# A change to a kernel

A Trainium2 kernel in raw Bass. Each change is traced through the code before it is run; then its result is given, and at the end why.

## The inputs

From the reference program:

~~~python
D_MODEL = 1024
BATCH = 1
SEQ = 256
DEPTH = 4
N_MIXERS = 3
HEAD_DIM = 64
RMS_EPS = 1e-6
SWA_Q_HEADS = D_MODEL // HEAD_DIM
SWA_KV_HEADS = SWA_Q_HEADS // 4
SWA_WINDOW = 128
ROPE_THETA = 150000.0
GLA_HEADS = 4
GLA_DK = D_MODEL // 2
GLA_DV = D_MODEL
GLA_RANK = 16
GLA_TAU = 16.0
GLA_CHUNK = 64
FOX_HEADS = D_MODEL // HEAD_DIM
FOX_BLOCK = 128
D_FF = -(-8 * D_MODEL // (3 * 256)) * 256
DEPTH_2 = 1
MIX_WIDTH = D_MODEL
WIDTH_A = MIX_WIDTH // 2
WIDTH_B = MIX_WIDTH - WIDTH_A
N_HEADS_A = WIDTH_A // HEAD_DIM
DIFF_V_DIM = 2 * HEAD_DIM
N_HEADS_B = WIDTH_B // DIFF_V_DIM
DILATED_PATTERNS = ((128, 1), (512, 4), (2048, 16))
D_FF_2 = 2816
CONV_WIDTH = 3
NUM_BUCKETS = 32
MAX_DISTANCE = 2048
N_BIAS_HEADS = N_HEADS_A + N_HEADS_B
Q_BLOCK = 128
EPS = 1e-6
NEG = -1e30
PROJ_WIDTH = 3 * WIDTH_A + 2 * N_HEADS_B * 2 * HEAD_DIM + WIDTH_B
_drawn_inputs = setup_inputs
def setup_inputs(seed=0):
    out = dict(first_inputs(seed))
    for name, value in second_inputs(seed + 1).items():
        if name != "x":
            out[name + "_2"] = value
    return out
def setup_inputs(seed=0):
    import zlib
    import numpy as np
    out = dict(_drawn_inputs(seed))
    spreads = {}
    factors = {'swa_sinks': 8.0,
     'gla_b_gate': 5.493,
     'gla_head_norm': 4.97,
     'q_norm_a_2': 8.0,
     'k_norm_a_2': 8.0,
     'q_norm_b_2': 6.807,
     'k_norm_b_2': 6.977,
     'lambda_q1_2': 3.159,
     'lambda_k1_2': 2.955,
     'lambda_q2_2': 16.102,
     'lambda_k2_2': 13.156,
     'conv_b_2': 5.098}
    for name, (base, spread) in spreads.items():
        noise = np.random.default_rng([zlib.crc32(name.encode()), seed]).standard_normal(out[name].shape)
        drawn = base * np.exp(spread * noise) if base else spread * noise
        out[name] = __import__('jax').numpy.asarray(drawn.astype(out[name].dtype))
    for name, factor in factors.items():
        out[name] = (out[name] * factor).astype(out[name].dtype)
    return out
~~~

## The kernel

This version passes the check below. Parts that the changes do not touch are left out, as marked.

~~~python
# ... lines 1 to 4 stand in the diff
from concourse import mybir
F32 = mybir.dt.float32
F32R = mybir.dt.float32r
BF16 = mybir.dt.bfloat16
ACT = mybir.ActivationFunctionType
ALU = mybir.AluOpType
AXX = mybir.AxisListType.X
P = 128
D = 1024
S = 256
C = D // P
FF = 2816
STEPS = FF // 256
UC = 256
UNIT = 2048
RAW = 6
CV = 3
# ... lines 22 to 32 left out
OUT_UNITS = 4
# ... lines 34 to 49 left out
class Plan:
# ... lines 51 to 53 left out
        self.uin, self.uout, self.uffn = [], [], []
# ... lines 55 to 63 left out
        self.norm = []
# ... lines 65 to 73 left out
        self.place = {m: "ffn" if m else "load" for m in range(n)}
# ... lines 75 to 78 left out
    def split_norm(self, n):
        return n - (self.final_norm is not None and n > self.final_norm)
# ... lines 81 to 84 left out
def program(nc, weights, ada, c_in, x_in, cst_in, par_in, w16_in, onehot_in, rows, scratch, out, kinds=KINDS):
    plan = Plan(kinds)
    L = plan.n
    U = plan.units
    ctx = ExitStack()
    with ctx:
        def sb(name, shape, dt=F32):
            return ctx.enter_context(nc.sbuf_tensor(name, shape, dt))
        def sem(name):
            return ctx.enter_context(nc.semaphore(name))
        raw = sb("raw", [P, RAW, UNIT])
        whi = sb("whi", [P, CV, UNIT], F32R)
        wlo = sb("wlo", [P, CV, UNIT], F32R)
        adar = sb("adar", [P, 2, UNIT])
        acc = sb("acc", [P, 2, 512])
        X = sb("X", [P, C, S])
        XN = sb("XN", [P, C, S])
        hhi = sb("hhi", [P, C, S], F32R)
        hlo = sb("hlo", [P, C, S], F32R)
# ... lines 104 to 113 left out
        MOD = sb("MOD", [P, 48 * len(kinds)])
# ... lines 115 to 132 left out
        V = XN[:].rearrange("p c s -> p (c s)").rearrange("p (t n) -> p t n", t=2)
        PS = ctx.enter_context(nc.psum_tensor("PS", [P, 8, 512], F32))
        bank = [PS[:, i, :] for i in range(8)]
# ... lines 136 to 151 left out
        par_in_s, cst_in_s, x_in_s = sem("par_loaded"), sem("cst_loaded"), sem("x_loaded")
        w16_in_s, oh_in_s = sem("w16_loaded"), sem("onehot_loaded")
        cst2_in_s = sem("cst_rest_loaded")
        raw_in = [sem(f"raw_loaded{i}") for i in range(RAW)]
        ada_in = [sem(f"ada_loaded{i}") for i in range(2)]
# ... lines 157 to 163 stand in the diff
        norm_h, norm_hi, norm_lo = sem("norm_scaled"), sem("norm_hi"), sem("norm_lo")
        final_w, x_root, x_rooted = sem("final_weights"), sem("final_root"), sem("x_times_root")
        norm_add, out_half = sem("squares_added"), sem("last_out_block_half")
        x_ready, aff_s = sem("x_updated"), sem("norm_affine")
        bank_read = sem("projection_read")
        aux_in, aux_pe, aux_roots, aux_done = sem("aux_squares"), sem("aux_product"), sem("aux_roots"), sem("aux_done")
        small_pe, lc_done, lc_act = sem("narrow_projection"), sem("log_forget_vec"), sem("log_forget_act")
        lc_hi, lc_lo = sem("log_forget_hi"), sem("log_forget_lo")
        s_ready, s_masked, st_max, att_exp, att_den = (
            sem("scores_ready"), sem("scores_masked"), sem("max_ready"), sem("exp_ready"), sem("den_ready"))
        p_norm, p_comb, pt_ready, pt_read, pv_done = (
            sem("probs_normalised"), sem("probs_combined"), sem("probs_transposed"), sem("probs_copied"), sem("pv_ready"))
        o_hi, o_lo = sem("out_hi"), sem("out_lo")
        d_sq, d_sum, d_root, d_o = sem("diff_squares"), sem("diff_sums"), sem("diff_roots"), sem("diff_out32")
        sg_done, a32_done, ahi_done, alo_done = sem("silu_gate"), sem("act_product"), sem("act_hi"), sem("act_lo")
        cv_act, cv_vec = sem("conv_centre"), sem("conv_sides")
        g_act, g_vec, g_pe, g_kt = sem("gla_act"), sem("gla_vec"), sem("gla_pe"), sem("gla_keys_copied")
        vec_link, act_link = sem("vec_link"), sem("act_link")
        pro_act, pro_vec, pro_pe = sem("prologue_act"), sem("prologue_vec"), sem("prologue_pe")
        rel_ready = sem("bias_table_ready")
        rel_act, rel_vec, rel_pe = sem("bias_rows_copied"), sem("bias_table_low"), sem("bias_rows_ready")
        bias_out, bias_spread = sem("bias_stored"), sem("bias_repeated")
        bias_in = [sem(f"bias_loaded{i}") for i in range(2)]
        bias_add = sem("bias_counted")
        out_s = sem("stored")
        has_b2 = "b2" in kinds
        LOOP_ADA = [ADA_UNITS * (l + 1) - (2 if l < 2 else 0) for l in range(L)]
        def mixer_ada(l):
# ... lines 192 to 198 stand in the diff
            return bank[1] if h else bank[3] if s_ % 2 else bank[0]
        def out_bank(i, t):
            return bank[2][:, 0:S] if (i, t) == (OUT_UNITS - 1, 1) else bank[IB[i]][:, S * t:S * t + S]
# ... lines 202 to 245 left out
        def mixed(kind, p):
            if p < {"gla": 4, "fox": 3, "b2": 4}.get(kind, 0):
                return two(ahi[:, p // 2, :])[:, p % 2, :], two(alo[:, p // 2, :])[:, p % 2, :]
            return hhi[:, p, :], hlo[:, p, :]
# ... lines 250 to 261 stand in the diff
        def heads(ap):
            return ap.rearrange("p (h s) -> p h s", h=4)
        G_TMP, G_B, G_QF = (heads(flat_scr[:, 1024 * i:1024 * i + 1024]) for i in range(3))
# ... lines 265 to 272 stand in the diff
            return ap.rearrange("p h s -> p (h s)")
        def g_kf(h):
            return flat(G_TMP if h % 2 else G_KD).rearrange("p (c b s) -> p c b s", c=4, b=4)
        step_of = {"act": 0, "vec": 0, "pe": 0}
        def step(engine, name, ins):
            names, done = {"act": (GA, g_act), "vec": (GV, g_vec), "pe": (GP, g_pe)}[engine]
            assert names[step_of[engine]] == name
            step_of[engine] += 1
            ins.then_inc(done, 1)
        def gla_act(act, hi, read, root_set):
            def keys(h):
                act.wait_ge(g_vec, gv[f"dc{h}"])
                step("act", f"ef{h}", act.activation(g_kf(h), g_kf(h), ACT.Exp, scale=1.0 / TAU))
            def silu(b):
                act.preload_act_table(ACT.Silu)
                act.wait_ge(bank_read, reads[kinds.index("gla"), 9 + 2 * b])
                o = KT[:, 4 * b:4 * b + 4, :]
                step("act", f"silu{b}", act.activation(o, o, ACT.Silu))
                root_set()
            def square(h):
                if h >= 2:
                    act.wait_ge(g_pe, gp[f"sum{h - 2}"])
                step("act", f"sq{h}", act.activation(SCR[:, h % 2, :], bank[4 + h][:], ACT.Square))
            def root_of(h):
                if h >= 2:
                    act.wait_ge(g_vec, gv[f"on{h - 2}1"])
                act.wait_ge(g_pe, gp[f"sum{h}"])
                step("act", f"ln{h}", act.activation(SCR[:, 2 + h % 2, S:2 * S], bank[2 + h % 2][:, 0:S], ACT.Ln, scale=1.0 / S, bias=epsb[:]))
                act.wait_ge(g_act, ga[f"ln{h}"])
                step("act", f"rt{h}", act.activation(SCR[:, 2 + h % 2, 0:S], SCR[:, 2 + h % 2, S:2 * S], ACT.Exp, scale=-0.5))
            def out_hi(h):
                for e in range(2):
                    act.wait_ge(g_vec, gv[f"og{h}{e}"])
                    act.activation(mixed("gla", 2 * h + e)[0], G_GATED[h % 2][:, S * e:S * e + S], ACT.Copy).then_inc(o_hi, 1)
# ... lines 307 to 329 left out
            act.wait_ge(g_vec, gv["scan3"])
# ... lines 331 to 333 left out
            act.wait_ge(g_vec, gv["dqc"])
            step("act", "eq", act.activation(G_QF, G_TMP, ACT.Exp, scale=1.0 / TAU))
            act.wait_ge(g_vec, gv["dk"])
# ... lines 337 to 343 left out
            for b in range(2):
                act.wait_ge(g_pe, gp[f"kt{b}"])
                act.activation(flat(G_KDT)[:, 512 * b:512 * b + 512], bank[2 + b][:], ACT.Copy).then_inc(g_kt, 1)
# ... lines 347 to 349 left out
            keys(2)
            read(7)
# ... lines 352 to 362 stand in the diff
            root_of(0)
# ... lines 364 to 377 stand in the diff
            v.wait_ge(g_vec, gv[name])
        def gla_vec(v, lo, other_ada, other_read):
# ... lines 380 to 385 left out
            def keys(h):
                v.wait_ge(g_act, ga[f"ef{h}"])
                k = QT[:, 4 + h, :].rearrange("p (c s) -> p c s", c=4)
                vec_step(v, f"kf{h}", v.tensor_tensor(g_kf(h), g_kf(h), k.unsqueeze(2).to_broadcast([P, 4, 4, 64]), ALU.mult))
            def states(c):
# ... lines 391 to 406 stand in the diff
                    x, w = mixed("gla", 2 * h + e)
                    v.wait_ge(o_hi, o_hi0["gla"] + 2 * h + e + 1)
                    v.tensor_tensor(w, G_GATED[h % 2][:, S * e:S * e + S], x.bitcast(F32), ALU.subtract).then_inc(o_lo, 1)
# ... lines 410 to 416 left out
            v.tensor_tensor(rello[:], par("rel", 12)[0:32], relhi[:].bitcast(F32), ALU.subtract).then_inc(rel_vec, 1)
            v.wait_ge(g_pe, gp["gate"])
# ... lines 419 to 422 left out
            v.wait_ge(g_act, ga["ln1p"])
# ... lines 424 to 429 left out
            v.wait_ge(g_act, ga["eb"])
            vec_step(v, "qe", v.tensor_tensor(G_QE, G_QE, QT[:, 0:4, :], ALU.mult))
            v.wait_ge(g_act, ga["eq"])
# ... lines 433 to 435 left out
            v.wait_ge(g_act, ga["ek"])
# ... lines 437 to 440 left out
            v.wait_ge(g_pe, gp["kt1"])
# ... lines 442 to 445 left out
            v.wait_ge(g_pe, gp["at1"])
            decay(3)
            v.wait_ge(g_pe, gp["at0"])
            decay(2)
            keys(3)
# ... lines 451 to 469 stand in the diff
            out_low(2)
            gated(3)
            out_low(3)
            lo(14)
        def gla_pe(pe, narrow, unit):
            def clear(banks):
                for b in banks:
# ... lines 477 to 496 stand in the diff
                        for e in range(2):
                            pe.matmul(bank[4 + h][:, S * e + P * t:S * e + P * t + P], V[:, t, 256 * h + P * e:256 * h + P * e + P], G_AT[:, h, t, :],
                                      start=False, stop=True, skip_group_check=True)
            def out_state(c):
                for h in range(4):
                    pe.wait_ge(g_vec, gv[f"st{c - 1}{h}"])
# ... lines 503 to 506 left out
            def head_sum(h):
                pe.wait_ge(g_act, ga[f"sq{h}"])
                if h >= 2:
                    pe.wait_ge(g_act, ga[f"ln{h - 2}"])
                for e in range(2):
                    m = pe.matmul(bank[2 + h % 2][:, 0:S], ones, SCR[:, h % 2, S * e:S * e + S], start=(e == 0), stop=(e == 1))
                step("pe", f"sum{h}", m)
            step("pe", "alow", narrow(0, 2))
            unit(2)
            pe.wait_ge(g_act, ga["alow"])
# ... lines 517 to 526 left out
            pe.wait_ge(g_vec, gv["kd"])
# ... lines 528 to 534 left out
            pe.wait_ge(g_vec, gv["qf"])
            inside(1)
            inside(0)
            unit(7)
# ... lines 539 to 561 stand in the diff
            def load_unit(u, add=0, more=0):
                s_ = u % RAW
                loop = not isinstance(add, int)
                src = weights[bass.ds(sp.snap(u + more) if loop else u, 1)].rearrange("a p n -> p (a n)")
                if u >= RAW:
                    need = u - RAW + 1 + 6 * add
                    sp.wait_ge(lo_done, sp.snap(need) if loop else need)
                if loop:
                    sp.nop()
                sp.dma_start(raw[:, s_, :], src).then_inc(raw_in[s_], 16)
# ... lines 572 to 602 left out
            for l, kind in enumerate(kinds):
# ... lines 604 to 615 left out
                more = l + 1 < L
# ... lines 617 to 723 left out
        def _(act):
# ... lines 725 to 729 left out
            def hi(u, add=0):
                act.wait_ge(raw_in[u % RAW], 16 * (u // RAW + 1) + 16 * add)
                if u >= CV:
                    act.wait_ge(pe_unit, u - CV + 1 + 6 * add)
                act.activation(whi[:, u % CV, :], raw[:, u % RAW, :], ACT.Copy).then_inc(hi_done, 1)
            def softmax_set():
                act.preload_act_table_set("natural_log_exp_and_others")
# ... lines 737 to 756 left out
            def final_squares(n):
                act.wait_ge(norm_lo, C * (plan.split_norm(n) + 1))
                for k in range(0, C, 2):
                    act.activation(XN[:, k:k + 2, :], X[:, k:k + 2, :], ACT.Square).then_inc(norm_sq, 1 if k < C - 2 else 2)
# ... lines 761 to 763 left out
            def norm(n, l=None, which=0):
                if n and plan.place[n] != "scaled":
                    norm_roots(n)
                if n != plan.final_norm:
                    for k in range(C):
                        act.wait_ge(norm_h, C * plan.split_norm(n) + k + 1)
                        act.activation(hhi[:, k, :], XN[:, k, :], ACT.Identity, bias=MOD[:, 48 * l + 24 * which + k:48 * l + 24 * which + k + 1]).then_inc(norm_hi, 1)
# ... lines 771 to 779 left out
            act.wait_ge(pro_vec, 1)
            norm_roots(0)
# ... lines 782 to 789 stand in the diff
                u0 = plan.uin[l]
                aux = aux_units.get(kind, [])
                def unit_read(i, dst, scale=1.0):
                    act.wait_ge(pe_unit, u0 + i + 1)
# ... lines 794 to 802 left out
                def square_read(i):
# ... lines 804 to 806 left out
                    act.wait_ge(pe_unit, u0 + i + 1)
# ... lines 808 to 1050 left out
                def ffn_gate(s_, add=0):
# ... lines 1052 to 1065 left out
                    else:
                        act.wait_ge(pe_unit, (f if s_ == 0 else f + 2 + 3 * (s_ - 1)) + 1 + 6 * add)
                        if not (first and s_ == 0):
                            act.wait_ge(a32_done, STEPS * l + s_ + 2 * add)
                        src = half_bank(s_, 0)[:]
                    act.activation(SCR[:, 2, :], src, ACT.Silu).then_inc(sg_done, 1)
                def ffn_hi(s_, add=0):
                    act.wait_ge(a32_done, STEPS * l + s_ + 1 + 2 * add)
                    act.activation(ahi[:, s_ % 2, :], SCR[:, 3, :], ACT.Copy).then_inc(ahi_done, 1)
# ... lines 1075 to 1082 left out
                with act.Fori(0, 5) as i:
                    for st in range(2):
                        hi(f + 4 + 3 * st, add=i)
                        hi(f + 5 + 3 * st, add=i)
                        ffn_gate(1 + st, add=i)
# ... lines 1088 to 1093 stand in the diff
            n_link = [0]
            def link(ins):
                n_link[0] += 1
                ins.then_inc(vec_link, 1)
                v.wait_ge(vec_link, n_link[0])
# ... lines 1099 to 1104 stand in the diff
                elif isinstance(a, int) and a in (1, 2):
                    v.wait_ge(ada_early[2 * (a - 1) + h], 16)
                elif isinstance(a, int) and a < 4:
# ... lines 1108 to 1118 left out
            def ada_add(a, par_, col):
                v.wait_ge(ada_dot, 4 * a + 4)
                v.tensor_tensor(MOD[:, bass.ds(col, 4)], AS[:, par_, :], PAR[:, bass.ds(PAR_AT["ada_b"] + col, 4)], ALU.add).then_inc(ada_mod, 1)
# ... lines 1122 to 1126 left out
            def affine(l, which):
                v.wait_ge(ada_mod, ADA_UNITS * l + (3 if which == 0 else 9) + 1)
                sc = MOD[:, 48 * l + 8 + 24 * which:48 * l + 16 + 24 * which]
                v.scalar_tensor_tensor(out=AFF[:, which, :], in0=sc, scalar=1.0, in1=par("gain", 8, 8 * plan.norm[l] + 8 * which),
                                       op0=ALU.add, op1=ALU.mult).then_inc(aff_s, 1)
                v.wait_ge(aff_s, 2 * l + which + 1)
                if kinds[l] == "b2" and which == 0:
                    link(v.tensor_tensor(AFF[:, 0, :], AFF[:, 0, :], par("gain", 8, 8 * plan.final_norm), ALU.mult))
            def final_adds(n):
                for k, after in ((4, 5 * n + 5), (2, None), (1, None)):
                    if after:
                        v.wait_ge(norm_sq, after)
                    else:
                        v.wait_ge(norm_add, added[0])
                    added[0] += 1
                    v.tensor_tensor(XN[:, 0:k, :], XN[:, 0:k, :], XN[:, k:2 * k, :], ALU.add).then_inc(norm_add, 1)
            added = [0]
            def add_squares(n, a, b, group=None):
                if group:
                    v.wait_ge(norm_sq, 5 * n + group)
                else:
# ... lines 1148 to 1154 stand in the diff
                    v.scalar_tensor_tensor(out=hlo[:, k, :], in0=XN[:, k, :], scalar=MOD[:, 48 * l + 24 * which + k:48 * l + 24 * which + k + 1],
                                           in1=hhi[:, k, :].bitcast(F32), op0=ALU.add, op1=ALU.subtract).then_inc(norm_lo, 1)
                for k in range(C):
                    v.scalar_tensor_tensor(out=XN[:, k, :], in0=X[:, k, :], scalar=AFF[:, which, k:k + 1], in1=RB[:, 1, :],
# ... lines 1159 to 1164 stand in the diff
            v.memset(eps2[:], EPS * EPS)
            v.memset(epsb[:], EPS).then_inc(pro_vec, 1)
            v.wait_ge(par_in_s, 16)
            if has_b2:
                v.tensor_tensor(FW, par("gain", C, 8 * plan.final_norm), par("gain", C, 8 * plan.final_norm), ALU.mult).then_inc(final_w, 1)
# ... lines 1170 to 1172 left out
            v.tensor_tensor(lam[:, 0:2], lq[:, :, 0], lq[:, :, 1], ALU.mult).then_inc(pro_vec, 1)
# ... lines 1174 to 1191 left out
            lo(1)
            for l, kind in enumerate(kinds):
# ... lines 1194 to 1200 stand in the diff
                aux = aux_units.get(kind, [])
                def rope(i):
# ... lines 1203 to 1447 left out
                if kind == "b2":
# ... lines 1449 to 1495 left out
                    mask_max(7)
                    mixed_lo(5)
# ... lines 1498 to 1532 stand in the diff
                more = l + 1 < L
                a0 = LOOP_ADA[l]
                def ffn_act(s_, add=0):
                    if kind == "b2":
                        for h in range(2):
                            v.wait_ge(cv_act, 2 * s_ + h + 1 + 4 * add)
# ... lines 1539 to 1541 left out
                            for tap in range(2):
                                for t in range(2):
# ... lines 1544 to 1548 left out
                                    v.scalar_tensor_tensor(out=dst, in0=src, scalar=PAR[:, bass.ds(w, 1)], in1=dst, op0=ALU.mult, op1=ALU.add).then_inc(cv_vec, 1)
                        v.wait_ge(cv_vec, 8 * s_ + 8 + 16 * add)
                        val = SCR[:, 1, :]
                    else:
                        v.wait_ge(pe_unit, (f if s_ == 0 else f + 2 + 3 * (s_ - 1)) + 2 + 6 * add)
# ... lines 1554 to 1558 left out
                def act_lo(s_, add=0):
                    v.wait_ge(ahi_done, STEPS * l + s_ + 1 + 2 * add)
                    v.tensor_tensor(alo[:, s_ % 2, :], SCR[:, 3, :], ahi[:, s_ % 2, :].bitcast(F32), ALU.subtract).then_inc(alo_done, 1)
# ... lines 1562 to 1571 left out
                with v.Fori(0, 5) as i:
                    for st in range(2):
# ... lines 1574 to 1577 left out
                        if more:
                            ada_sum(a0 + 1 + st + 2 * i, 1, (a0 + 1 + st) % 2)
                        ffn_act(1 + st, add=i)
                        lo(f + 6 + 3 * st, add=i)
                        act_lo(1 + st, add=i)
# ... lines 1583 to 1604 stand in the diff
                for k_, (a, b) in enumerate(((0, 0), (0, 1), (1, 0))):
                    m = pe.matmul(o, w(a), h(b), start=first and k_ == 0, stop=last and k_ == 2, skip_group_check=True)
                return m
            def unit_ready(u, add=0):
                pe.wait_ge(lo_done, u + 1 + 6 * add)
# ... lines 1610 to 1612 left out
            def project(u, b, token_major=False, middle=None):
                unit_ready(u)
                for t in range(2):
# ... lines 1616 to 1618 left out
                    for c in range(C):
                        wt = lambda a: ws[a][:, u % CV, UC * c:UC * c + UC]
                        if token_major:
                            for k_, (a, x) in enumerate(((0, 0), (0, 1), (1, 0))):
                                m = pe.matmul(o, hs[x][:, c, P * t:P * t + P], wt(a), start=(c == 0 and k_ == 0), stop=(c == C - 1 and k_ == 2))
# ... lines 1624 to 1630 stand in the diff
                    pe.matmul(bank[b][:], none, none[:, 0:1].to_broadcast([P, 512]), start=True, stop=True)
                for _ in range(idle):
                    pe.matmul(bank[0][:], full[:, 0:P], full[:, 0:512], start=True, stop=True)
# ... lines 1634 to 1640 stand in the diff
                        for t in range(2):
                            for a in range(2):
                                pe.matmul(bank[b][:, S * t:S * t + S], ws[a][:, (u + b) % CV, P * t:P * t + P], source(0)[0], start=False, stop=False, skip_group_check=True)
                    before(0)
                    for b in range(2):
                        for t in range(2):
# ... lines 1647 to 1652 stand in the diff
                                              lambda x: source(c)[x], False, c == C - 1)
# ... lines 1654 to 1665 stand in the diff
                        pe.wait_ge(norm_sq, 5 * n + c // 2 + 1)
                    m = pe.matmul(bank[3][:, 0:S], ones, XN[:, c, :], start=(c == 0), stop=(c == C - 1))
                m.then_inc(norm_sum, 1)
            def first_high(m):
                def high():
                    pe.wait_ge(norm_hi, C * m + 1)
                return high
            def norm_parts(m):
                def before(c):
                    pe.wait_ge(norm_lo, C * m + c + 1)
# ... lines 1676 to 1680 left out
            for l, kind in enumerate(kinds):
# ... lines 1682 to 1688 left out
                def unit(i, middle=None):
                    if kind == "gla":
                        pe.wait_ge(bank_read, reads[l, i - 2])
                    elif i >= 3:
                        pe.wait_ge(bank_read, reads[l, {3: 0, 4: 1}.get(i, i - 2)])
                    project(u0 + i, unit_bank(kind, i), i in VALUE_UNITS[kind], middle)
# ... lines 1695 to 1710 left out
                def scores(p):
# ... lines 1712 to 1718 left out
                    def part(h, q):
# ... lines 1720 to 1780 left out
                def out_part(p):
# ... lines 1782 to 1787 left out
                    for b in range(2):
                        for t in range(2):
                            m = mixed_part(u + b, p, out_bank(b, t), t, p == 0 and t == 0, p == PAIRS - 1)
# ... lines 1791 to 1797 stand in the diff
                    gla_pe(pe, narrow, unit)
                    pe.wait_ge(bank_read, reads[l, IN_UNITS[kind] - 1])
# ... lines 1800 to 1930 left out
                for i in range(2, OUT_UNITS):
                    unit_ready(plan.uout[l] + i)
                    for t in range(2):
                        for p in range(PAIRS):
                            m = mixed_part(plan.uout[l] + i, p, out_bank(i, t), t, p == 0, p == PAIRS - 1)
                        if i == OUT_UNITS - 1 and t == 0:
                            m.then_inc(out_half, 1)
                    m.then_inc(pe_unit, 1)
                sum_squares(plan.norm[l] + 1)
                f = plan.uffn[l]
                before = norm_parts(plan.split_norm(plan.norm[l] + 1))
                def half(u, s_, h, add):
# ... lines 1943 to 1947 left out
                    m.then_inc(pe_unit, 1)
                def up_bank_free(s_, add):
                    if kind == "b2":
                        pe.wait_ge(cv_vec, 8 * (s_ - 1) + 8 + 16 * add)
                    else:
                        pe.wait_ge(a32_done, STEPS * l + s_ + 2 * add)
                def down(u, s_, add=0):
                    unit_ready(u, add)
                    pe.wait_ge(alo_done, STEPS * l + s_ + 1 + 2 * add)
                    for c in range(C):
                        o = down_bank(c)
# ... lines 1959 to 1968 stand in the diff
                        up_bank_free(1 + st, i)
                        half(f + 3 + 3 * st, 1 + st, 1, i)
                        down(f + 4 + 3 * st, st, i)
# ... lines 1972 to 2073 left out
~~~

## The check

Each version is built for the chip and then run in the instruction-level simulator with its race detector on. The run must end, and the outputs must be finite and agree with the reference within bounds. A version can fail by a data race, a semaphore race, a deadlock, NaN or inf, wrong values, a read of memory that it has not written, or a refusal by the build. The simulator fills memory that was never written with NaN and refuses most reads of bytes that still belong to an earlier tile.

## Change 1, to the kernel above

~~~diff
--- before.py
+++ after.py
@@ -1,4 +1,5 @@
 from contextlib import ExitStack
+import itertools
 import math
 import numpy as np
 import concourse.bass as bass
@@ -157,7 +158,8 @@
         ada_early = [sem(f"ada_early_loaded{i}") for i in range(4)]
         ada_first = [sem(f"ada_first_layer_loaded{i}") for i in range(2)]
         hi_done, lo_done, pe_unit = sem("hi_split"), sem("lo_split"), sem("unit_multiplied")
-        y_done = sem("down_bank_done")
+        y_done = sem("down_chunk_done")
+        lo_first = sem("second_unit_low_half_first_chunks")
         c_in_s, c_act = sem("c_loaded"), sem("c_silu")
         ada_dot, ada_mod = sem("ada_rows_dotted"), sem("ada_ready")
         norm_sq, norm_sum, norm_r = sem("norm_squares"), sem("norm_sums"), sem("norm_roots")
@@ -192,7 +194,7 @@
             return range(LOOP_ADA[l - 1] + STEPS, LOOP_ADA[l]) if l else range(4, LOOP_ADA[0])
         SQUARES = ((0, 2), (2, 2), (4, 2), (6, 1), (7, 1))
         def adds_to(n):
-            return sum({"ffn": 3, "out": 5, "scaled": 3}.get(plan.place[m], 0) for m in range(n))
+            return sum({"ffn": 4, "out": 5, "scaled": 3}.get(plan.place[m], 0) for m in range(n))
         def down_bank(c):
             return bank[4 + c // 2][:, S * (c % 2):S * (c % 2) + S] if c < C - 1 else bank[2][:, 0:S]
         def half_bank(s_, h):
@@ -250,12 +252,12 @@
         o_hi0 = {k: 8 * kinds.index(k) for k in kinds}
         GV = (["z", "ls"] + [f"scan{h}" for h in range(4)] + ["dq", "dqc", "qe", "dk", "kd", "qf"]
               + ["df1", "dc1", "df0", "dc0", "kf1", "kf0", "df3", "dc3", "df2", "dc2", "kf3", "kf2"]
-              + [f"st0{h}" for h in range(4)] + ["att"] + [f"st{c}{h}" for c in (1, 2) for h in range(4)]
+              + [f"st{c}{h}" for c in (0, 1) for h in range(4)] + ["att"] + [f"st2{h}" for h in range(4)]
               + sum([[f"on{h}{e}", f"og{h}{e}"] for h in range(4) for e in range(2)], []))
-        GA = (["alow", "abs", "eneg", "ln1p", "el", "eb", "eq", "ek", "ef1", "ef0", "ef3", "ef2", "silu0", "sq0", "sq1", "ln0", "rt0", "ln1", "rt1"]
-              + ["sq2", "sq3", "silu1", "ln2", "rt2", "ln3", "rt3"])
-        GP = (["alow", "gate", "kt0", "kt1", "at1", "at0", "at3"] + [f"up0{h}" for h in range(4)] + ["at2"]
-              + [f"up{c}{h}" for c in (1, 2) for h in range(4)] + ["o"] + [f"sum{h}" for h in range(4)])
+        GA = (["alow", "abs", "eneg", "ln1p", "el", "eb", "eq", "ek", "ef1", "ef0", "ef3", "ef2", "sq0", "sq1", "ln0", "rt0", "ln1", "rt1"]
+              + ["sq2", "sq3", "silu0", "ln2", "rt2", "ln3", "rt3", "silu1"])
+        GP = (["alow", "gate", "kt0", "kt1", "at1", "at0", "at3"] + [f"up{c}{h}" for h in range(4) for c in (0, 1)] + ["at2"]
+              + [f"up2{h}" for h in range(4)] + ["o"] + [f"sum{h}" for h in range(4)])
         gv = {n: i + 1 for i, n in enumerate(GV)}
         ga = {n: i + 1 for i, n in enumerate(GA)}
         gp = {n: i + 1 for i, n in enumerate(GP)}
@@ -265,8 +267,8 @@
         G_QE, G_KD = heads(adar[:, 0, 0:1024]), heads(adar[:, 0, 1024:2048])
         G_KDT, G_ST = heads(adar[:, 1, 0:1024]), heads(adar[:, 1, 1024:2048])
         STATE = (G_ST, G_TMP, G_B)
-        def state_bank(h):
-            return bank[2 + h // 2][:, S * (h % 2):S * (h % 2) + S]
+        def state_bank(c, h):
+            return bank[(4 if c == 1 else 2) + h // 2][:, S * (h % 2):S * (h % 2) + S]
         G_AT = acc[:].rearrange("p a b -> p (a b)").rearrange("p (h t q) -> p h t q", h=4, t=2)
         G_NORMED, G_GATED = (SCR[:, 4, :], acc[:, 0, :]), (SCR[:, 5, :], acc[:, 1, :])
         def flat(ap):
@@ -352,11 +354,6 @@
             hi(10)
             read(8)
             hi(11)
-            read(9)
-            hi(12)
-            silu(0)
-            read(10)
-            hi(13)
             act.wait_ge(g_pe, gp["o"])
             square(0)
             square(1)
@@ -364,14 +361,19 @@
             root_of(1)
             square(2)
             square(3)
+            read(9)
+            silu(0)
+            hi(12)
+            read(10)
+            hi(13)
+            root_of(2)
+            root_of(3)
             out_hi(0)
             out_hi(1)
             read(11)
             silu(1)
+            out_hi(2)
             hi(14)
-            root_of(2)
-            root_of(3)
-            out_hi(2)
             out_hi(3)
         def vec_step(v, name, ins):
             step("vec", name, ins)
@@ -391,16 +393,17 @@
                 for h in range(4):
                     v.wait_ge(g_pe, gp[f"up{c}{h | 1}"])
                     if c == 0:
-                        vec_step(v, f"st{c}{h}", v.tensor_copy(STATE[0][:, h, :], state_bank(h)))
+                        vec_step(v, f"st{c}{h}", v.tensor_copy(STATE[0][:, h, :], state_bank(c, h)))
                     else:
                         vec_step(v, f"st{c}{h}", v.scalar_tensor_tensor(out=STATE[c][:, h, :], in0=STATE[c - 1][:, h, :], scalar=EL[:, 4 * h + c:4 * h + c + 1],
-                                                                        in1=state_bank(h), op0=ALU.mult, op1=ALU.add))
+                                                                        in1=state_bank(c, h), op0=ALU.mult, op1=ALU.add))
             def gated(h):
                 v.wait_ge(g_act, ga[f"rt{h}"])
                 for e in range(2):
                     part = slice(S * e, S * e + S)
                     vec_step(v, f"on{h}{e}", v.scalar_tensor_tensor(out=G_NORMED[h % 2][:, part], in0=bank[4 + h][:, part], scalar=par("hnorm", 1, e),
                                                                     in1=SCR[:, 2 + h % 2, 0:S], op0=ALU.mult, op1=ALU.mult))
+                    v.wait_ge(g_act, ga[f"silu{h // 2}"])
                     vec_step(v, f"og{h}{e}", v.tensor_tensor(G_GATED[h % 2][:, part], G_NORMED[h % 2][:, part], KT[:, 2 * h + e, :], ALU.mult))
             def out_low(h):
                 for e in range(2):
@@ -451,19 +454,19 @@
             keys(2)
             lo(9)
             states(0)
+            states(1)
             v.wait_ge(g_pe, gp["at2"])
             v.wait_ge(bias_out, 16)
             vec_step(v, "att", v.tensor_tensor(acc[:].rearrange("p a b -> p (a b)").rearrange("p (a b) -> p a b", b=64),
                                                PS[:, 6:8, :].rearrange("p a b -> p (a b)").rearrange("p (a b) -> p a b", b=64),
                                                cst("chunk", 64).unsqueeze(1).to_broadcast([P, 16, 64]), ALU.mult))
+            states(2)
             lo(10)
-            states(1)
             lo(11)
-            states(2)
+            gated(0)
+            gated(1)
             lo(12)
             lo(13)
-            gated(0)
-            gated(1)
             out_low(0)
             out_low(1)
             gated(2)
@@ -477,20 +480,21 @@
                     pe.matmul(bank[b][:], zeros[:], zeros[:, 0:1].to_broadcast([16, 512]), start=True, stop=True)
             def inside(h):
                 pe.wait_ge(g_vec, gv[f"kf{h}"])
-                for c in range(4):
-                    for b in range(4):
+                for half in range(2):
+                    for b, c in itertools.product(range(4), (2 * half, 2 * half + 1)):
                         r = 64 * (c % 2)
                         col = 256 * (h % 2) + P * (c // 2) + r + SUB * b
                         m = pe.matmul(bank[6 + h // 2][r:r + 64, col:col + SUB], g_kf(h)[:, c, b, :], G_QF[:, h, 64 * c + SUB * b:64 * c + SUB * b + SUB],
                                       start=True, stop=True)
                 step("pe", f"at{h}", m)
-            def up(c):
-                r = 64 * (c % 2)
+            def up(*chunks):
                 for h in range(4):
-                    if c and h % 2 == 0:
-                        pe.wait_ge(g_vec, gv[f"st{c - 1}{h + 1}"])
-                    step("pe", f"up{c}{h}", pe.matmul(state_bank(h), G_KDT[r:r + 64, h, P * (c // 2):P * (c // 2) + P],
-                                                      V[r:r + 64, c // 2, 256 * h:256 * h + 256], start=True, stop=True))
+                    for c in chunks:
+                        r = 64 * (c % 2)
+                        if c == 2 and h % 2 == 0:
+                            pe.wait_ge(g_vec, gv[f"st0{h + 1}"])
+                        step("pe", f"up{c}{h}", pe.matmul(state_bank(c, h), G_KDT[r:r + 64, h, P * (c // 2):P * (c // 2) + P],
+                                                          V[r:r + 64, c // 2, 256 * h:256 * h + 256], start=True, stop=True))
             def out_inside():
                 for t in range(2):
                     for h in range(4):
@@ -539,23 +543,19 @@
             inside(3)
             pe.wait_ge(g_kt, 2)
             pe.wait_ge(bank_read, reads[kinds.index("gla"), 7])
-            up(0)
+            pe.wait_ge(rel_act, 1)
+            up(0, 1)
             inside(2)
-            unit(8)
-            up(1)
-            pe.wait_ge(rel_act, 1)
+            unit(8, lambda: up(2))
             pe.wait_ge(g_vec, gv["att"])
             clear((4, 5, 6, 7))
             out_inside()
             out_state(1)
-            unit(9)
-            up(2)
             out_state(2)
-            unit(10)
             step("pe", "o", out_state(3))
-            unit(11, lambda: (head_sum(0), head_sum(1)))
-            head_sum(2)
-            head_sum(3)
+            unit(9, lambda: (head_sum(0), head_sum(1)))
+            unit(10, lambda: (head_sum(2), head_sum(3)))
+            unit(11)
         block = ctx.enter_context(nc.Block())
         @block.sync
         def _(sp):
@@ -782,8 +782,6 @@
             hi(0)
             hi(1)
             for l, kind in enumerate(kinds):
-                if l:
-                    softmax_set()
                 if kind == "b2":
                     norm_roots(plan.final_norm)
                 norm(plan.norm[l], l, 0)
@@ -1088,6 +1086,7 @@
                         hi(f + 6 + 3 * st, add=i)
                         ffn_hi(1 + st, add=i)
                 if l + 1 < L:
+                    softmax_set()
                     hi(plan.uin[l + 1] + 1)
         @block.vector
         def _(v):
@@ -1099,6 +1098,11 @@
             def lo(u, add=0):
                 v.wait_ge(hi_done, u + 1 + 6 * add)
                 v.tensor_tensor(wlo[:, u % CV, :], raw[:, u % RAW, :], whi[:, u % CV, :].bitcast(F32), ALU.subtract).then_inc(lo_done, 1)
+            def lo_part(u, part):
+                v.wait_ge(hi_done, u + 1)
+                half = slice(UNIT // 2 * part, UNIT // 2 * part + UNIT // 2)
+                e = v.tensor_tensor(wlo[:, u % CV, half], raw[:, u % RAW, half], whi[:, u % CV, half].bitcast(F32), ALU.subtract)
+                e.then_inc(lo_done if part else lo_first, 1)
             def ada_sum(a, h, par_):
                 if isinstance(a, int) and 4 <= a < LOOP_ADA[0]:
                     v.wait_ge(ada_first[h], 16 * (a - 4) + 16)
@@ -1148,7 +1152,7 @@
                     v.wait_ge(norm_add, added[0])
                 added[0] += 1
                 v.tensor_tensor(XN[:, a, :], XN[:, a, :], XN[:, b, :], ALU.add).then_inc(norm_add, 1)
-            def norm(n, l=None, which=0):
+            def norm(n, l=None, which=0, between=None):
                 v.wait_ge(norm_r, n + (plan.final_norm is None or n < plan.final_norm))
                 def low(k):
                     v.wait_ge(norm_hi, C * plan.split_norm(n) + k + 1)
@@ -1159,6 +1163,8 @@
                                            op0=ALU.mult, op1=ALU.mult).then_inc(norm_h, 1)
                     if k >= 2:
                         low(k - 2)
+                    if k == 3 and between:
+                        between()
                 low(C - 2)
                 low(C - 1)
             link(v.memset(zeros[:], 0.0))
@@ -1194,7 +1200,7 @@
                 if l == 0:
                     v.wait_ge(x_in_s, 16)
                 affine(l, 0)
-                norm(plan.norm[l], l, 0)
+                norm(plan.norm[l], l, 0, (lambda: lo_part(plan.uin[l] + 1, 1)) if l else None)
                 if l:
                     ada_read(LOOP_ADA[l - 1] + 10)
                 u0 = plan.uin[l]
@@ -1498,35 +1504,36 @@
                     recips(7)
                     mixed_lo(6)
                     mixed_lo(7)
-                for i in range(OUT_UNITS):
+                def x_add(i, t):
+                    k = 2 * i + t
+                    v.scalar_tensor_tensor(out=X[:, k, :], in0=out_bank(i, t), scalar=MOD[:, 48 * l + 16 + k:48 * l + 17 + k], in1=X[:, k, :],
+                                           op0=ALU.mult, op1=ALU.add).then_inc(x_ready, 1)
+                for i in range(OUT_UNITS - 1):
                     if i:
                         lo(plan.uout[l] + i + 2)
                     if l == 0 and i == 2:
                         ada_sum(9, 1, 1)
                         ada_read(9)
-                    if i == OUT_UNITS - 1:
-                        add_squares(plan.norm[l] + 1, 4, 5, 3)
-                        add_squares(plan.norm[l] + 1, 0, 4)
-                    else:
-                        v.wait_ge(pe_unit, plan.uout[l] + i + 1)
+                    v.wait_ge(pe_unit, plan.uout[l] + i + 1)
                     if i == 0:
                         v.wait_ge(ada_mod, ADA_UNITS * l + 5 + 1)
                         if kind == "b2":
                             v.wait_ge(x_ready, 8 * plan.norm[l])
-                    for t in range(2):
-                        k = 2 * i + t
-                        if i == OUT_UNITS - 1:
-                            if t == 0:
-                                v.wait_ge(out_half, l + 1)
-                            else:
-                                v.wait_ge(pe_unit, plan.uout[l] + i + 1)
-                        v.scalar_tensor_tensor(out=X[:, k, :], in0=out_bank(i, t), scalar=MOD[:, 48 * l + 16 + k:48 * l + 17 + k], in1=X[:, k, :],
-                                               op0=ALU.mult, op1=ALU.add).then_inc(x_ready, 1)
+                    x_add(i, 0)
+                    x_add(i, 1)
                     if i == 1:
                         add_squares(plan.norm[l] + 1, 0, 1, 1)
                     elif i == 2:
                         add_squares(plan.norm[l] + 1, 2, 3, 2)
                         add_squares(plan.norm[l] + 1, 0, 2)
+                v.wait_ge(out_half, l + 1)
+                x_add(OUT_UNITS - 1, 0)
+                add_squares(plan.norm[l] + 1, 4, 5, 3)
+                add_squares(plan.norm[l] + 1, 0, 4)
+                lo_part(plan.uffn[l] + 1, 0)
+                v.wait_ge(pe_unit, plan.uout[l] + OUT_UNITS)
+                x_add(OUT_UNITS - 1, 1)
+                lo_part(plan.uffn[l] + 1, 1)
                 affine(l, 1)
                 norm(plan.norm[l] + 1, l, 1)
                 f = plan.uffn[l]
@@ -1583,22 +1590,22 @@
                         if more:
                             ada_add(a0 + st + 2 * i, st, 4 * a0 + 4 * st + 8 * i)
                 n = plan.norm[l + 1] - (kinds[l + 1] == "b2") if more else None
-                for k in range(8):
-                    if k < 6:
-                        v.wait_ge(y_done, 4 * l + k // 2 + 1)
-                    elif k == 6:
-                        v.wait_ge(y_done, 4 * l + 4)
+                for k in range(C):
+                    if k < C - 1:
+                        v.wait_ge(y_done, (C - 1) * l + k + 1)
                     else:
                         v.wait_ge(pe_unit, f + FFN_UNITS)
                     v.scalar_tensor_tensor(out=X[:, k, :], in0=down_bank(k), scalar=MOD[:, 48 * l + 40 + k:48 * l + 41 + k],
                                            in1=X[:, k, :], op0=ALU.mult, op1=ALU.add).then_inc(x_ready, 1)
                     if more and k == 3:
                         add_squares(n, 0, 1, 1)
+                    elif more and k == 4:
+                        add_squares(n, 2, 3, 2)
                     elif more and k == 5:
-                        add_squares(n, 2, 3, 2)
+                        add_squares(n, 0, 2)
                 if more:
                     add_squares(n, 4, 5, 3)
-                    lo(plan.uin[l + 1] + 1)
+                    lo_part(plan.uin[l + 1] + 1, 0)
         @block.tensor
         def _(pe):
             def split_product(o, w, h, first, last):
@@ -1624,7 +1631,7 @@
                         else:
                             m = split_product(o, lambda a: wt(a)[:, P * t:P * t + P], lambda x: hs[x][:, c, :], c == 0, c == C - 1)
                 m.then_inc(pe_unit, 1)
-            def project_pair(u, before, idle=0, source=lambda c: (hhi[:, c, :], hlo[:, c, :]), high=None, cleared=()):
+            def project_pair(u, before, idle=0, source=lambda c: (hhi[:, c, :], hlo[:, c, :]), high=None, cleared=(), first_low=None):
                 full = CST[:].bitcast(BF16)
                 none = full[:, 2 * (CST_AT["masks"] + P):2 * (CST_AT["masks"] + P) + P]
                 for b in cleared:
@@ -1634,7 +1641,10 @@
                 for b in range(2):
                     pe.matmul(bank[b][:], zeros[:], zeros[:, 0:1].to_broadcast([16, 512]), start=True, stop=True)
                 unit_ready(u)
-                unit_ready(u + 1)
+                if first_low:
+                    pe.wait_ge(lo_first, first_low)
+                else:
+                    unit_ready(u + 1)
                 if high:
                     high()
                     for b in range(2):
@@ -1647,6 +1657,8 @@
                             pe.matmul(bank[b][:, S * t:S * t + S], whi[:, (u + b) % CV, P * t:P * t + P], source(0)[1], start=False, stop=False, skip_group_check=True)
                 for c in range(1 if high else 0, C):
                     before(c)
+                    if first_low and c == C // 2:
+                        unit_ready(u + 1)
                     for b in range(2):
                         for t in range(2):
                             m = split_product(bank[b][:, S * t:S * t + S], lambda a: ws[a][:, (u + b) % CV, UC * c + P * t:UC * c + P * t + P],
@@ -1654,12 +1666,12 @@
                         if c == C - 1:
                             m.then_inc(pe_unit, 1)
             def sum_squares(n):
-                parts = {"ffn": (0, 2, 6, 4, 7), "out": (0, 6, 7)}.get(plan.place[n], range(C))
+                parts = {"ffn": (0, 6, 4, 7), "out": (0, 6, 7)}.get(plan.place[n], range(C))
                 for c in parts:
                     if c in (6, 7):
                         pe.wait_ge(norm_sq, 5 * n + c - 2)
                     elif plan.place[n] == "ffn":
-                        pe.wait_ge(norm_add, adds_to(n) + c // 2 + 1)
+                        pe.wait_ge(norm_add, adds_to(n) + (3 if c == 0 else 4))
                     elif plan.place[n] == "out":
                         pe.wait_ge(norm_add, adds_to(n) + 5)
                     elif c % 2 == 0:
@@ -1791,7 +1803,7 @@
                         if p == PAIRS - 1:
                             m.then_inc(pe_unit, 1)
                 before = norm_parts(plan.split_norm(plan.norm[l]))
-                project_pair(u0, before, 8, high=first_high(plan.split_norm(plan.norm[l])))
+                project_pair(u0, before, 8, high=first_high(plan.split_norm(plan.norm[l])), first_low=2 * l)
                 if l == 0:
                     pe.wait_ge(cst2_in_s, 16)
                 if kind == "gla":
@@ -1959,10 +1971,10 @@
                         for t in range(2):
                             m = split_product(o, lambda a: ws[a][:, u % CV, D * t + P * c:D * t + P * c + P],
                                               lambda x: acts[x][:, s_ % 2, S * t:S * t + S], False, True)
-                        if s_ == STEPS - 1 and c in (1, 3, 5, 6):
+                        if s_ == STEPS - 1 and c < C - 1:
                             m.then_inc(y_done, 1)
                     m.then_inc(pe_unit, 1)
-                project_pair(f, before, 3, high=first_high(plan.split_norm(plan.norm[l] + 1)), cleared=(4, 5, 6, 7, 2))
+                project_pair(f, before, 3, high=first_high(plan.split_norm(plan.norm[l] + 1)), cleared=(4, 5, 6, 7, 2), first_low=2 * l + 1)
                 with pe.Fori(0, 5) as i:
                     for st in range(2):
                         half(f + 2 + 3 * st, 1 + st, 0, i)
~~~

### Trace

1. Diff in order.
   - `itertools` import; `y_done` renamed; new semaphore `lo_first`.
   - `adds_to`: an "ffn" norm counts 4 adds, was 3.
   - GV, GA and GP reordered; `state_bank(c, h)` puts chunk 1 in banks 4 and 5.
   - `gla_act`, `gla_vec`, `gla_pe`: silu later, `up(0, 1)` interleaved, `up(2)` inside unit 8, head sums inside units 9 and 10.
   - `softmax_set()` moved to the end of the layer.
   - `lo_part` halves the low split of unit u+1; `norm` gains `between`; `project_pair` gains `first_low`.
   - Out-projection tail rewritten with `x_add`.
   - FFN tail: `y_done` raised per chunk, with new waits, one more add, and new `sum_squares` parts.

2. Are the gla lists consistent with issue order? Act issues sq0, sq1, ln0, rt0, ln1, rt1, sq2, sq3, silu0, ln2, rt2, ln3, rt3, silu1, the same as GA. Vector issues states(0), states(1), att, states(2), the same as GV. PE issues up00, up10, up01, up11, up02, up12, up03, up13, at2, up20 to up23, o, the same as GP. The assert in `step` holds for these.

3. Do states and products share a bank? `states(0)` for h=0 waits `up0{h | 1}` = up01, after which bank 2 is complete. PE is then on up11, into bank 4. For h=2 the wait is up03, and bank 3 is complete. `states(1)` waits up11 for bank 4 and up13 for bank 5. `up(2)` rewrites bank 2 after st01 and bank 3 after st03. `clear((4, 5, 6, 7))` waits `att`, which vector issues after states(1). Every read here waits for the whole bank, so the suspicion closes. The earlier users of banks 4 and 5 and the producer of `rel_act` are in omitted lines.

4. Can gla deadlock? `gated(0)` issues on00, then waits silu0. Act reaches silu0 after sq3 and `read(9)`. sq2 needs sum0, which sits inside unit 9 and needs sq0, already issued. Unit 9 needs lo(9), issued before states(0). sum2 in unit 10 needs sq2 and ln0; lo(10) comes before `gated(0)`. `root_of(2)` needs on01 and `root_of(3)` needs on11, both available after silu0. `gated(2)` waits silu1, which needs unit 11; lo(11) is also before `gated(0)`. `out_low(0)` waits for `out_hi(0)`, issued after `root_of(3)`. No cycle appears.

5. Does `lo_first` count correctly? For l=0, `first_low=2 * l` is 0, which is falsy, so `unit_ready(u + 1)` is used. FFN of layer 0: one increment, wait 1. Input of layer 1: second increment, wait 2. FFN of layer 1: third, wait 3. Only `lo_part(.., 0)` increments it. Part 0 covers columns 0 to 1023; chunk c uses `UC * c`, so c=0..3 lie there, and at c=4 PE runs `unit_ready(u + 1)`. `lo_done` rises once per unit, in part 1. In `norm`, part 1 follows k=3 and needs only `hi(uin+1)`, issued by act at the end of the previous layer. This closes.

6. Out-projection tail: lo(uout+3) and lo(uout+4) run in the loop and unit f+1 goes through `lo_part`, assuming uffn follows uout by four units, as the old `lo(plan.uout[l] + i + 2)` calls imply. Adds are still five: (0,1), (2,3), (0,2), (4,5), (0,4). `x_add(3, 0)` waits `out_half`; by `out_bank`, half t=1 of the last unit lies in bank 2, while half 0 lies in `IB[3]`. The read and the running product are therefore kept in separate banks, provided `IB[3]` is not 2; that list is omitted.

7. FFN adds: k=3 adds (0,1), k=4 adds (2,3), k=5 adds (0,2), and (4,5) follows, so four. `sum_squares` waits base+3 for c=0 and base+4 for c=4, taking 6 and 7 directly. Row 2 is now inside row 0. c=0 starts and c=7 stops. Values agree.

8. The FFN tail on PSUM. PE in `down`, last step, runs c=0..7 with `if s_ == STEPS - 1 and c < C - 1: m.then_inc(y_done, 1)`. Seven increments a layer match `v.wait_ge(y_done, (C - 1) * l + k + 1)`; layer 0 k=0 waits 1, k=6 waits 7; layer 1 k=0 waits 8. The counts are right. Which banks are in use? `down_bank(c)` is `bank[4 + c // 2]` at column `S * (c % 2)`:
   - c=0: bank 4, columns 0 to 255.
   - c=1: bank 4, columns 256 to 511.
   - c=2 and 3: bank 5.
   - c=4 and 5: bank 6.
   - c=6: bank 7.
   - c=7: bank 2.

   PE raises `y_done` to 1 with the last matmul of c=0 and goes straight on to c=1: two t times three split products, six matmuls into bank 4. Nothing between c=0 and c=1 waits for vector.

9. What does vector do at that value? For k=0, `v.scalar_tensor_tensor(out=X[:, k, :], in0=down_bank(k), ...)` reads bank 4, columns 0 to 255, all 128 partitions, once `y_done` is 1. Could some other line hold it until c=1 is done? Before k=0 only the low split and activation work of earlier steps is printed; the lines between the loop and the tail are partly omitted. The wait on `y_done` is the only printed wait that concerns this read. The earlier wait, `4 * l + k // 2 + 1` with increments at c in (1, 3, 5, 6), made k=0 wait for c=1, so a read of bank 4 began with both halves written. That wait went with the change.

10. Do disjoint columns help? The Trainium skill's PSUM page says that a TensorE write and a VectorE read in the same bank and quadrant at once collide, disjoint columns included; the hardware neither arbitrates nor stalls, and semaphores should guard by bank. The same overlap arises at k=2 against c=3 and k=4 against c=5. k=6 reads bank 7 while c=7 writes bank 2, which is safe.

11. Moved `softmax_set()`: it precedes a Copy and the next roots. The table-set page says that cheap functions such as copy are in every set, so it closes.

12. Ranking: counts, step lists and waits hold elsewhere. Chunks 0, 2 and 4 of the last down product leave a vector read and PE writes in one bank with no order between them, at the end of the first layer already. The forecast is a PSUM bank conflict, reported as a data race.

Verdict before the run: it fails with a data race (chance of passing: 8 in 100).

### Result

The version failed with a data race.

~~~text
PsumBankConflict: PSUM bank conflict (core 0): DVE READ(PS) and the earlier PE WRITE(PS) both use PSUM bank 4, partitions 0-31, and nothing orders them: the earlier instruction is PE instruction #2177 and engine DVE is only synchronized with PE instructions through #2171.
Prior Instruction I-6212 :  PE Matmult out=[dt.float32@PS_set+2304:[[4096, 128], [1, 256]]] in=[dt.float32r@ahi_set+256:[[1024, 128], [1, 256]], dt.float32r@wlo_set+1152:[[6144, 128], [1, 128]]] start_tensor_calc=False stop_tensor_calc=True tile_size=(128, 128) tile_position=(0, 0)  update:S[down_chunk_done]++1
Current Instruction I-3226 : DVE TensorScalarPtr wait:S[down_chunk_done]>=1 out=[dt.float32@X_set:[[2048, 128], [1, 256]]] in=[dt.float32@PS_set+2048:[[4096, 128], [1, 256]], dt.float32@MOD_set+40:[[240, 128], [1, 1]], dt.float32@X_set:[[2048, 128], [1, 256]]] op0=AluOpType.mult reverse0=False op1=AluOpType.add reverse1=False apply_transpose=False is_tensor_scalar_addr=False is_scalar_tensor_tensor=True is_tensor_tensor_scan=False negate_second_output=False  update:S[x_updated]++1
~~~

## Trying a fix

Steps 8 to 10 found this: DVE I-3226, released at `down_chunk_done` 1, reads bank 4 at offset 2048 while PE #2177, the last matmul of chunk 1, writes at 2304. Each read must wait for its bank's last chunk; pairs 2/3 and 4/5 share the slip.

~~~diff
--- before.py
+++ after.py
@@ -1593,5 +1593,5 @@
                 for k in range(C):
                     if k < C - 1:
-                        v.wait_ge(y_done, (C - 1) * l + k + 1)
+                        v.wait_ge(y_done, (C - 1) * l + min(k | 1, C - 2) + 1)
                     else:
                         v.wait_ge(pe_unit, f + FFN_UNITS)
~~~

Within a layer the waits become 2, 2, 4, 4, 6, 6, 7, so every vector read of banks 4 to 6 follows both chunks of its bank, and bank 7 holds chunk 6 alone. PE still raises seven counts and waits for none of these reads, so no deadlock arises there. The added squares keep their order. The remaining risk is a second fault in the rearranged gla part or in left-out bank users, hidden by the first. Chance of passing: 85 in 100.

The patched version passed the check.

The run confirms that whole-bank waits suffice in the simulator, and the check reports no second fault; it was not run on a chip. The patch cures: the reads of chunks 0, 2 and 4 wait one count longer, giving up only their forbidden overlap with the next chunk. The forecast's "waits for none of these reads" is too broad: `sum_squares` waits for adds behind them, but after all seven counts of that layer.

## Why change 1 failed

The deciding rule is exclusion by bank: one engine's read and TensorE's write in one bank and quadrant need an order between them, as the Trainium skill's PSUM page states. Before the change, one count per finished bank supplied that order. By that page a chip that overlaps the two accesses raises `PSUM_COLLISION` and can return wrong reads; not run there.

The trace in hindsight. Steps 8 to 10 decided it, with the right banks, the right six matmuls and the right cause. Step 9 is false in "the lines between the loop and the tail are partly omitted": the Fori body's `ada_add` is directly followed by `n = plan.norm[l + 1] ...` and the k loop, so nothing is left out there. Its "only the low split and activation work" also passes over the printed `ada_sum` and `ada_add`. The finding depends on neither. Step 3 leaves the earlier users of banks 4 and 5 and the producer of `rel_act` to omitted lines, and step 6 leaves `IB[3]` likewise. The patched version keeps every other part of the change, the moved `softmax_set()`, the four-add count and both uses of `first_low` included. Its pass shows no fault in any of them in the simulator.

To carry over. When a completion signal is moved from per bank to per chunk, map each chunk to its PSUM bank and check that the reader released by it cannot overlap TensorE writes of a later chunk in the same bank and quadrant, even at other columns.
